# A change to a kernel

A Trainium2 kernel in raw Bass. Each change is traced through the code before it is run; then its result is given, and at the end why.

## The inputs

From the reference program:

~~~python
D_MODEL = 1024
BATCH = 1
SEQ = 2048
DEPTH = 2
CHUNK = 64
EPS = 1e-6
NEG_INF = -1e30
S5_WIDTH = D_MODEL // 2
S5_GROUP = 16
S5_GROUPS = S5_WIDTH // S5_GROUP
S5_STATE = 64
S5_DT_MIN = 1e-3
S5_DT_MAX = 1e-1
SWA_HEAD_DIM = 64
SWA_HEADS = (D_MODEL // 2) // SWA_HEAD_DIM
SWA_KV_HEADS = 2
SWA_GROUP = SWA_HEADS // SWA_KV_HEADS
SWA_WIDTH = SWA_HEADS * SWA_HEAD_DIM
SWA_KV_WIDTH = SWA_KV_HEADS * SWA_HEAD_DIM
SWA_WINDOW = 128
WIN_CHUNKS = SWA_WINDOW // CHUNK
KEY_BLOCK = WIN_CHUNKS * CHUNK
T5_BUCKETS = 32
T5_MAX_DIST = SWA_WINDOW
EVEN_IN = 2 * S5_WIDTH + 2 * SWA_WIDTH + 2 * SWA_KV_WIDTH
EVEN_MIX = S5_WIDTH + SWA_WIDTH
GLA_HEADS = 4
GLA_DK = D_MODEL // 8
GLA_DV = D_MODEL // 4
GLA_K_WIDTH = GLA_HEADS * GLA_DK
GLA_V_WIDTH = GLA_HEADS * GLA_DV
GLA_GATE_RANK = 16
GLA_TAU = 16.0
ODD_IN = 2 * GLA_K_WIDTH + 2 * GLA_V_WIDTH + GLA_GATE_RANK
ODD_MIX = GLA_V_WIDTH
N_EVEN = (DEPTH + 1) // 2
N_ODD = DEPTH // 2
~~~

The reference program's inputs, by name, type and shape:

~~~text
x: float32 [1, 2048, 1024]
norm_w: float32 [2, 1024]
final_norm: float32 [1024]
rel_bias_table: float32 [32, 8]
ev_w_in: float32 [1, 1024, 2304]
ev_w_out: float32 [1, 1024, 1024]
s5_lam_re: float32 [1, 32, 64]
s5_lam_im: float32 [1, 32, 64]
s5_log_dt: float32 [1, 32]
s5_b_re: float32 [1, 32, 64, 16]
s5_b_im: float32 [1, 32, 64, 16]
s5_c_re: float32 [1, 32, 16, 64]
s5_c_im: float32 [1, 32, 16, 64]
s5_d: float32 [1, 512]
s5_w_glu: float32 [1, 512, 512]
s5_b_glu: float32 [1, 512]
swa_sinks: float32 [1, 8]
od_w_in: float32 [1, 1024, 3088]
od_w_out: float32 [1, 1024, 1024]
gla_w_a2: float32 [1, 16, 512]
gla_b_a: float32 [1, 512]
gla_norm: float32 [1, 1024]
~~~

## The kernel

This version passes the check below. Parts that the changes do not touch are left out, as marked.

~~~python
import math
from collections import namedtuple
from contextlib import ExitStack
import numpy as np
import concourse.bass as bass
from concourse import mybir
F32 = mybir.dt.float32
F32R = mybir.dt.float32r
ALU = mybir.AluOpType
ACT = mybir.ActivationFunctionType
AX_X = mybir.AxisListType.X
ds = bass.ds
# ... lines 13 to 104 left out
class Gate:
    def __init__(self, nc, c, base, ht_hi_at, ht_lo_at):
# ... lines 107 to 117 left out
        (self.w_in, self.b_in, self.g_hi_done, self.gg_done, self.g_lo_done, self.w_hi_done, self.w_lo_done, self.half_b,
         self.am_done) = (c.sem("glu_" + n) for n in ("w_in", "b_in", "g_hi_done", "gg_done", "g_lo_done", "w_hi_done",
# ... lines 120 to 158 left out
def even_layer(nc, c, prm, scr, ht_hi, ht_lo, cst, base, glu, banks):
# ... lines 160 to 267 left out
    (made, nrow_in, ssq_done, var_done, rstd_done, xn_done, turned, hi_done, lo_done, w_hi_done, w_ready, acc_full,
     acc_free, th_done) = (c.sem(n) for n in (
        "made", "nrow_in", "ssq_done", "var_done", "rstd_done", "xn_done", "turned", "hi_done", "lo_done", "w_hi_done",
# ... lines 271 to 609 left out
    def scalar(act):
# ... lines 611 to 627 left out
        def split(g):
# ... lines 629 to 631 left out
            a.copy(w_hi[g % 2][:], raw_of(g)).then_inc(w_hi_done, 1)
# ... lines 633 to 741 left out
        for p in range(13, p_end):
# ... lines 743 to 777 left out
            if p == 141:
                act.wait_ge(glu.w_in, 16)
                a.copy(ht_hi[:, 4:8, cols(1)], glu.raw_lo[:, 4:8, cols(1)]).then_inc(glu.w_hi_done, 1)
# ... lines 781 to 795 left out
    def vector(dve):
# ... lines 797 to 921 left out
        def split(g):
            dve.wait_ge(w_hi_done, g + 1)
# ... lines 924 to 1007 left out
        for p in range(12, p_end):
# ... lines 1009 to 1051 left out
            if p == 142:
                dve.wait_ge(glu.w_hi_done, 1)
                d.tensor_tensor(ht_lo[:, 4:8, cols(1)], glu.raw_lo[:, 4:8, cols(1)], ht_hi.ap().bitcast(F32)[:, 4:8, cols(1)],
                                ALU.subtract).then_inc(glu.w_lo_done, 1)
            if p in (140, 143):
# ... lines 1057 to 1061 left out
                d.tensor_tensor(glu.g_lo[0][h][:], glu.first[h][:], glu.g_hi[0].ap().bitcast(F32)[:, 2 * h:2 * h + 2],
                                ALU.subtract).then_inc(glu.g_lo_done, 1)
# ... lines 1064 to 1200 left out
    carried = {
# ... lines 1202 to 1213 left out
        "w_hi_done": (w_hi_done, N_GRP), "w_ready": (w_ready, N_GRP), "acc_full": (acc_full, n_acc), "acc_free": (acc_free, n_acc),
# ... lines 1215 to 1223 left out
def gates_output_odd(nc, c, prm, scr, out, ht_hi, ht_lo, ht_hi_at, ht_lo_at, cst, base, glu, bank, carried, first_layer):
# ... lines 1225 to 1300 left out
    (w_hi_done, w_hi_done_0), (w_ready, w_ready_0), (acc_full, acc_full_0), (acc_free, acc_free_0), (x_in, x_in_0) = (
        carried[n] for n in ("w_hi_done", "w_ready", "acc_full", "acc_free", "x_in"))
# ... lines 1303 to 1310 left out
    g_hi_done, g_lo_done, wg_lo_done, half_b = glu.g_hi_done, glu.g_lo_done, glu.w_lo_done, glu.half_b
# ... lines 1312 to 1340 left out
    def sync(sp):
# ... lines 1342 to 1435 left out
        sp.wait_ge(g_lo_done, 2)
# ... lines 1437 to 1573 left out
    def scalar(act):
        s = nc.scalar
        def split_g(b, k):
            j, n = GLU_BUF[b], 4 * (b - 1) + k
            if n == 0:
# ... lines 1579 to 1581 left out
                act.wait_ge(g_lo_done, 2)
# ... lines 1583 to 1586 left out
            if n >= 2:
                act.wait_ge(g_lo_done, 2 + n - 1)
# ... lines 1589 to 1647 left out
        def split(g):
# ... lines 1649 to 1651 left out
            s.copy(w_hi[g % 2][:], w_raw[:, g % 2]).then_inc(w_hi_done, 1)
# ... lines 1653 to 1735 left out
    def vector(dve):
        v = nc.vector
        def split(g):
            dve.wait_ge(w_hi_done, w_hi_done_0 + g)
# ... lines 1740 to 1808 left out
        def lower_g(b, k):
# ... lines 1810 to 1812 left out
            v.tensor_tensor(g_lo[j][k // 2][:, k % 2], g_copy[n % 2], g_hi[j].ap().bitcast(F32)[:, k],
                            ALU.subtract).then_inc(g_lo_done, 1)
# ... lines 1815 to 1885 left out
            v.scalar_tensor_tensor(m_on[:, j], m_on[:, j], 0.5, m_sil[:, j], ALU.mult, ALU.mult).then_inc(mul_done, 1)
        def lower(t):
            j = t % 2
            dve.wait_ge(m_hi_done, m_hi_done_0 + t + 1)
            v.tensor_tensor(m_lo[j][:], m_on[:, j], m_hi[j].ap().bitcast(F32), ALU.subtract).then_inc(m_lo_done, 1)
        dve.wait_ge(prm_in, 176)
        for n in range(n_slots):
            m = pair_at(n)
            if n >= 1:
                evacuate(n - 1)
            for k in gates_at(n - 1):
                (gate_min if k % 2 else gate_log)(k)
            if is_pair(m - 1):
                advance(m - 1)
            if is_pair(m - 2):
                take(m - 2)
            if m + 2 >= 0 and (m + 2) % 2 == 0 and is_block((m + 2) // 2):
                prepare((m + 2) // 2)
            if n >= 1 and accs[n - 1][0] >= R0 and n < 99:
                silu(n - 1)
            if n % 4 == 1 and n // 4 + 1 < N_GRP:
                split(n // 4 + 1)
            if m + 3 >= 0 and (m + 3) % 2 == 0 and is_block((m + 3) // 2):
                cumulate((m + 3) // 2)
            if is_pair(m + 1):
                mask(m + 1)
            for k in gates_at(n):
                if k % 2 == 0:
                    gate_min(k)
            for k in gates_at(n - 1):
                if k % 2 == 1:
                    gate_log(k)
            if n == 98:
                gated(0)
            for k in WF_LOW_AT.get(n, ()):
                if k == 3:
                    lower(0)
                dve.wait_ge(wf_hi_done, wf_hi_done_0 + k + 1)
                v.scalar_tensor_tensor(wf_lo[:, k], wf_raw[:, k], wn[:, k:k + 1], wf_hi[:, k].bitcast(F32),
                                       ALU.mult, ALU.subtract).then_inc(wf_ready, 1)
            if n >= 99:
                silu(n - 1)
        gated(1)
        lower(1)
        dve.wait_ge(fn_in, fn_in_0 + 16)
        for t in range(NT):
            j = t % 2
            dve.wait_ge(xf_in[j], xf_in_0[j] + 16 * (t // 2 + 1))
            for q in range(2):
                dve.wait_ge(f_full, f_full_0 + 2 * t + q + 1)
                part = slice(q * BLK, (q + 1) * BLK)
                v.tensor_tensor(xt[:, j, part], facc[2 * j + q], xt[:, j, part], ALU.add).then_inc(x_done, 1)
            if t + 2 < NT:
                gated(t + 2)
                lower(t + 2)
            dve.wait_ge(f_rstd, f_rstd_0 + t + 1)
            for q in range(2):
                part = slice(q * BLK, (q + 1) * BLK)
                v.scalar_tensor_tensor(xt[:, j, part], xt[:, j, part], frstd[:, j:j + 1], fn[:, part], ALU.mult,
                                       ALU.mult).then_inc(y_done, 1)
    def tensor(pe):
        ident = cst["ident"]
        def products(n, k0):
            g, b = accs[n]
            t = slice(b * BLK, (b + 1) * BLK)
            j = g % 2
            for k in range(k0, k0 + KT // 2):
                for q, (w, h) in enumerate(((w_hi, ht_hi), (w_lo, ht_hi), (w_hi, ht_lo))):
                    mm = pe.matmul(acc[n % 4], w[j][:, k, :], h[:, k, t], start=(k == 0 and q == 0),
                                   stop=(k == KT - 1 and q == 2))
            return mm
        def low_products(n):
            g, b = accs[n]
            pe.wait_ge(to_lo, to_lo_0 + 8 * n + 8)
            for k in range(KT):
                for q, h in enumerate((ht_hi, ht_lo)):
                    mm = pe.matmul(acc[n][0:4 * RANK], w_low[:, k], h[:, k, cols(b)],
                                   start=(k == 0 and q == 0), stop=(k == KT - 1 and q == 1))
            return mm
        def gate_products(i):
# ... lines 1966 to 1981 stand in the diff
                                   stop=(k == 3 and r == 2))
            mm.then_inc(glu_full, 1)
        def out_products(m):
            j = m % 2
            t = slice(ORD[m] * P, (ORD[m] + 1) * P)
            if m % 4 == 0:
                pe.wait_ge(mix_lo_done, 4 * (ORD[m] // 4) + 4)
                pe.wait_ge(att_lo_done, m // 4 + 1)
            if m == 0:
                pe.wait_ge(g_lo_done, 2 + 12)
            if m == 1:
                pe.wait_ge(mix_lo_done, N_GLU)
            if m >= 2:
                pe.wait_ge(x1_done, x1_done_0 + 2 * m - 2)
            for k in range(KT):
                if m == 0:
                    pe.wait_ge(wo_lo_done, wo_lo_done_0 + k + 1)
                for r, (x, w) in enumerate(((ht_hi, wo_hi), (ht_lo, wo_hi), (ht_hi, wo_lo))):
                    for q in range(2):
                        mm = pe.matmul(out_acc[2 * j + q], x[:, k, t], w[k][:, q * BLK:(q + 1) * BLK],
                                       start=(k == 0 and r == 0), stop=(k == KT - 1 and r == 2))
                if m == NT - 1 and k == 2:
                    mm.then_inc(wo_free, 1)
            mm.then_inc(o_full, 1)
        def turn_out(m):
            pe.wait_ge(hn_done, hn_done_0 + m + 1)
            for h in range(2):
                if m:
                    pe.wait_ge(to_lo, to_lo_0 + 2 * m - 1 + h)
                else:
                    pe.wait_ge(mix_lo_done, N_GLU)
                for k in range(4):
                    mm = pe.transpose(pt[h][:, k], hn[:, (4 * h + k) * P:(4 * h + k + 1) * P], ident[:])
                mm.then_inc(o_turned, 1)
        def gates(b):
            if b == 0:
                pe.wait_ge(prm_in, 176)
                pe.wait_ge(acc_free, acc_free_0 + 4)
            else:
                pe.wait_ge(abs_done, 4 * b)
                pe.wait_ge(m_done, 4 * b)
            for h in range(GH):
                rows = slice(2 * RANK * h, 2 * RANK * (h + 1))
                pe.matmul(ps_z[h], w2[rows], low[rows, cols(b)], start=True, stop=True).then_inc(z_ps, 1)
        def first(m):
            i, p = divmod(m, 2)
            s, t = i % 2, slice(p * P, (p + 1) * P)
            if p == 0:
                pe.wait_ge(qk, qk_0 + (4 * (i + 1)))
                pe.wait_ge(s_parts, s_parts_0 + (4 * (i + 1)))
            if m >= 1:
                pe.wait_ge(kv_ready, kv_ready_0 + m)
                pe.wait_ge(att_ready, att_ready_0 + m)
            for q in range(2):
                pe.matmul(ps_att[:, q * CHUNK:(q + 1) * CHUNK], kk[:, s, p, q:q + 2].rearrange("p a t -> p (a t)"),
                          qg[:, s, p * P + q * CHUNK:p * P + (q + 1) * CHUNK], start=True, stop=True)
            pe.transpose(ps_kv[:, 0], ks[:, s, p].rearrange("p a t -> p (a t)"), ident[:])
            pe.transpose(ps_kv[:, 1], x4[:, s, 3, t], ident[:])
            pe.transpose(ps_kv[:, 2], x4[:, s, 4, t], ident[:]).then_inc(kv_done, 1)
        def second(m):
            i, p, j = m // 2, m % 2, m % 2
            values = kv[:, j, 1:3].rearrange("p a t -> p (a t)")
            pe.wait_ge(kv_ready, kv_ready_0 + m + 1)
            pe.wait_ge(att_ready, att_ready_0 + m + 1)
            if m >= 2:
                pe.wait_ge(on_ready, on_ready_0 + m - 1)
            if m >= 1:
                pe.wait_ge(state_ready, state_ready_0 + m)
            if m % PAIRS == 0:
                pe.matmul(ps_o[j], att[:, j], values, start=True, stop=True).then_inc(o_done, 1)
            else:
                pe.matmul(ps_o[j], att[:, j], values, start=True, stop=False)
                pe.matmul(ps_o[j], qs[:, i % 2, p].rearrange("p a t -> p (a t)"), state[:], start=False,
                          stop=True).then_inc(o_done, 1)
            pe.matmul(ps_s[j], kv[:, j, 0], values, start=True, stop=True).then_inc(st_done, 1)
        def third(m):
            j = m % 2
            pe.wait_ge(on_ready, on_ready_0 + m + 1)
            if m >= 1:
                pe.wait_ge(ot_done, ot_done_0 + m)
# ... lines 2062 to 2132 left out
        glu = Gate(nc, c, base, hi_at, lo_at)
# ... lines 2134 to 2178 left out
~~~

## The check

Each version is built for the chip and then run in the instruction-level simulator with its race detector on. The run must end, and the outputs must be finite and agree with the reference within bounds. A version can fail by a data race, a semaphore race, a deadlock, NaN or inf, wrong values, a read of memory that it has not written, or a refusal by the build. The simulator fills memory that was never written with NaN and refuses most reads of bytes that still belong to an earlier tile.

## Change 1, to the kernel above

~~~diff
--- before.py
+++ after.py
@@ -1966,16 +1966,15 @@
             b, q = divmod(i, 4)
             if i == 0:
                 pe.wait_ge(first_layer["g_ready"], NGRP)
-                pe.wait_ge(g_lo_done, 2)
+                pe.wait_ge(wg_lo_done, 1)
             if i == 1:
                 pe.wait_ge(first_layer["m_ready"], SEQ // CHUNK)
-                pe.wait_ge(wg_lo_done, 1)
             if i >= 3:
                 pe.wait_ge(tanh_glu, i - 2)
             at_ = BLK + q * P
             for k in range(4):
-                if b and q == 0:
-                    pe.wait_ge(g_lo_done, 4 * b + k - 1)
+                if q == 0:
+                    pe.wait_ge(g_lo_done, 4 * b + k - 1 if b else k // 2 + 1)
                 g_k, g_rest = g_hi[GLU_BUF[b]][:, k], g_lo[GLU_BUF[b]][k // 2][:, k % 2]
                 for r, (w, x) in enumerate(((ht_hi, g_k), (ht_lo, g_k), (ht_hi, g_rest))):
                     mm = pe.matmul(glu_acc[i % 3], w[:, 4 + k, at_:at_ + P], x, start=(k == 0 and r == 0),
~~~

### Trace

1. The diff, hunk by hunk, all inside `gate_products(i)` on TensorE.
 - `i == 0`: `pe.wait_ge(g_lo_done, 2)` is replaced by `pe.wait_ge(wg_lo_done, 1)`.
 - `i == 1`: `pe.wait_ge(wg_lo_done, 1)` is removed; the `m_ready` wait stays.
 - In the k loop, the condition `b and q == 0` becomes `q == 0`, and the value is `4 * b + k - 1 if b else k // 2 + 1`.
 - Memory concerned: `ht_hi`/`ht_lo` chunks 4:8 in block 1, `g_hi[GLU_BUF[0]]`, `g_lo[GLU_BUF[0]][0..1]`, bank `glu_acc[0]`. No shape, index or operand changes.

2. Values of the new waits. The conditional expression covers the whole second argument.
 - i=0 (b=0, q=0): k=0 waits 1, k=1 waits 1, k=2 waits 2, k=3 waits 2.
 - i=1,2,3 (q≠0): no wait in the loop.
 - i=4 (b=1): k=0..3 waits 3, 4, 5, 6. For other b the value is `4b+k-1`, as before.

3. Who increments `g_lo_done`? The odd part names `glu.g_lo_done`. The first layer's DVE runs, under `if p in (140, 143)`, `d.tensor_tensor(glu.g_lo[0][h][:], ... g_hi[0] ... [:, 2 * h:2 * h + 2], ...).then_inc(glu.g_lo_done, 1)`. That is two increments, 1 and 2. Later `lower_g(b, k)` adds one per n = 4(b-1)+k, so (b=1,k=0) gives 3, matching the wait at i=4. All printed increments come from one DVE queue, which is strict FIFO, and the values only grow.

4. Does value 1 cover the bytes read at k=0 and 1? The reads are `g_lo[..][k // 2][:, k % 2]`: tile 0 for k=0,1 and tile 1 for k=2,3. If p=140 carries h=0 and p=143 carries h=1, value 1 means tile 0 is complete and value 2 means tile 1 is. The line setting h is left out; increasing p going with increasing h is the natural reading, and nothing printed contradicts it. The increment is attached to the subtraction itself, so it fires at completion.

5. Is `g_hi` covered as well? PE reads `g_hi[..][:, k]` in the first two products of each k. The subtraction for h reads exactly columns 2h and 2h+1 of `g_hi[0]`, so it must itself come after their production; the wait for this sits in omitted lines. Once the DVE has read them and incremented, PE at k=0,1 is ordered behind columns 0,1, and at k=2,3 behind columns 2,3. The buffer agrees if `GLU_BUF[0]` is 0, which the old code equally needed and this diff leaves alone.

6. Weights at i=0. PE reads `w[:, 4 + k, at_:at_ + P]` with at_ = 512..639, then 640, 768, 896: block 1. `ht_hi[:, 4:8, cols(1)]` is copied by ACT at p=141 with `glu.w_hi_done`; the DVE at p=142 waits for it and writes `ht_lo[:, 4:8, cols(1)]`, incrementing `glu.w_lo_done`, alias `wg_lo_done`. Formerly i=0 was protected because `g_lo_done` 2 comes from p=143, after p=142 on the same queue. With that wait gone from the top, could `ht_lo` be read early? The moved `pe.wait_ge(wg_lo_done, 1)` stands before the first matmul and orders both ACT's copy and the DVE's subtraction.

7. Removed wait at i=1. TensorE passes i=0 first, having waited `wg_lo_done` 1 and, at k=2, `g_lo_done` 2. So i=1..3 inherit all four columns of both halves. Only one printed increment feeds `w_lo_done`, so the value 1 is unambiguous.

8. PSUM. The first matmul into `glu_acc[0]` may now start before the p=143 subtraction ends. Does a DVE access between p=142 and 143 use that bank? The printed guard for the bank is `first_layer["g_ready"]` at NGRP, still ahead of the matmul; bank 1 keeps `m_ready`, and from i=3 `tanh_glu` guards. The p=143 operation itself touches only `first`, `g_hi`, `g_lo`. Bank placement is in omitted lines, so this stays the residual risk.

9. Deadlock. The DVE steps at 140, 142 and 143 belong to the first layer; PE's matmuls at i=0 follow its first-layer work and formerly needed the same p=143. Each new wait value is reached no later than the old one. The wait between matmuls of an open group changes no `start` or `stop`; no other group is issued in between.

10. Downstream. `mm.then_inc(glu_full, 1)` follows k=3, so anyone seeing `glu_full` 1 is still ordered after `g_lo_done` 2.

11. Weighing: data dependencies are matched per half, and no printed line leads to a fault. The riskiest new access is the k=0 matmul reading `g_lo[0][0]` before tile 1 exists; the wait `k // 2 + 1` closes it. The forecast is a pass, with doubt on the unseen h order and bank use near p=143.

Verdict before the run: it passes the check (chance of passing: 90 in 100).

### Result

The version passed the check.

## Why change 1 passed

A near version failed with a data race:

~~~text
RaceCondition: Single-core race (core 0)
WRITE(ht_lo) without proper synchronization with prior op READ(ht_lo) which is PE instruction #2371, but this WRITE is only synchronized with PE instructions through #2357.
Prior Instruction I-12713 :  PE Matmult out=[dt.float32@bank0_set:[[512, 128], [1, 512]]] in=[dt.float32r@glu_g_hi0_51_set:[[2048, 128], [1, 512]], dt.float32r@ht_lo_set+8704:[[16384, 128], [1, 128]]] start_tensor_calc=False stop_tensor_calc=False tile_size=(128, 128) tile_position=(0, 0) 
[cut]
~~~

From that version to this one:

~~~diff
--- before.py
+++ after.py
@@ -1967,8 +1967,7 @@
             if i == 0:
                 pe.wait_ge(first_layer["g_ready"], NGRP)
-                pe.wait_ge(glu.w_hi_done, 1)
+                pe.wait_ge(wg_lo_done, 1)
             if i == 1:
                 pe.wait_ge(first_layer["m_ready"], SEQ // CHUNK)
-                pe.wait_ge(wg_lo_done, 1)
             if i >= 3:
                 pe.wait_ge(tanh_glu, i - 2)
~~~

The easiest place to break is the first product group, i = 0. With `at_` = 512 it reads `ht_hi` and `ht_lo` chunks 4 to 7 in block 1. In the printed lines, the `ht_lo` part is written only at `p == 142`, which increments `glu.w_lo_done`, the alias `wg_lo_done`. Before the change, `pe.wait_ge(g_lo_done, 2)` covered it, if the second subtraction is the one at p = 143. The new k = 0 wait asks for only 1, which the p = 140 step meets, so it no longer covers it. `pe.wait_ge(wg_lo_done, 1)` at i = 0 does, and since the DVE waited on `glu.w_hi_done` before that subtraction, ACT's copy is covered too.

The near version had `pe.wait_ge(glu.w_hi_done, 1)` there and kept the low-half wait at i = 1. Its message names a matmul in bank0 reading `ht_lo_set+8704` against `glu_g_hi0`. Chunk 4, column 512 is 4·2048 + 512 = 8704, so this is i = 0, k = 0, the `(ht_lo, g_k)` product, unordered with a later WRITE of `ht_lo`. The message does not name the writer; it is likely the p = 142 subtraction. The deciding rule, from the code and the message: a semaphore covers only writes ordered before its increment.

On a chip. No chip run of this version is shown, and a pass in the simulator leaves that open.

The trace in hindsight. Step 6 decided it: it asked whether `ht_lo` could be read early and closed on the moved wait, and the near run shows that very read racing. The recounts agree: waits 1, 1, 2, 2 at i = 0 and 3 to 6 at i = 4. Step 4 guessed that p = 140 carries h = 0 and p = 143 carries h = 1, and step 5 leaned on a left-out wait for `g_hi`. The pass reports no race there. Step 8's doubt about a DVE access to the bank near p = 143 is likewise settled for the simulator only; the message does confirm that the i = 0 group writes bank0.

To carry over. When one late wait is split into smaller per-part waits, list every other buffer that the late value also covered through queue order, and check that each has a wait that covers its last writer before the first read.
